# A change to a kernel

A Trainium2 kernel in Tile. Each change is traced through the code before it is run; then its result is given, and at the end why.

## The inputs

From the reference program:

~~~python
D_MODEL = 1024
BATCH = 1
SEQ = 2048
DEPTH = 1
D_MIX = D_MODEL
GLA_WIDTH = D_MIX // 2
GLA_HEADS = 4
GLA_DK = GLA_WIDTH // 2 // GLA_HEADS
GLA_DV = GLA_WIDTH // GLA_HEADS
GLA_RANK = 16
GLA_TAU = 16.0
GLA_CHUNK = 64
DSA_WIDTH = D_MIX - GLA_WIDTH
DSA_HEADS = 8
DSA_DH = DSA_WIDTH // DSA_HEADS
DSA_PATTERN = ((128, 1), (512, 4), (2048, 16))
DSA_BLOCK = 128
REL_BUCKETS = 32
REL_MAX_DIST = 2048
D_FF = 4 * D_MODEL
EPS = 1e-6
NEG = -1e30
IN_SPLITS = (
    GLA_HEADS * GLA_DK,
    GLA_HEADS * GLA_DK,
    GLA_WIDTH,
    GLA_WIDTH,
    GLA_RANK,
    DSA_WIDTH,
    DSA_WIDTH,
    DSA_WIDTH,
)
D_IN = sum(IN_SPLITS)
kernel_name = "hymba_gla_dilated_swa_block"
_drawn_inputs = setup_inputs
def setup_inputs(seed: int = 0) -> dict:
    key = jax.random.key(seed)
    ks = jax.random.split(key, 16)
    f32 = jnp.float32
    nrm = lambda k, shape, scale: jax.random.normal(k, shape, f32) * scale
    return {
        "x": jax.random.normal(ks[0], (BATCH, SEQ, D_MODEL), f32),
        "attn_norm_g": 1.0 + nrm(ks[1], (DEPTH, D_MODEL), 0.02),
        "w_in": nrm(ks[2], (DEPTH, D_MODEL, D_IN), D_MODEL ** -0.5),
        "gla_gate_w2": nrm(ks[3], (DEPTH, GLA_RANK, GLA_HEADS * GLA_DK), GLA_RANK ** -0.5),
        "gla_gate_b": nrm(ks[4], (DEPTH, GLA_HEADS * GLA_DK), 0.1),
        "gla_norm_g": 1.0 + nrm(ks[5], (DEPTH, GLA_WIDTH), 0.02),
        "rel_bias": nrm(ks[6], (REL_BUCKETS, DSA_HEADS), 0.1),
        "w_out": nrm(ks[7], (DEPTH, D_MIX, D_MODEL), D_MIX ** -0.5),
        "mlp_norm_g": 1.0 + nrm(ks[8], (DEPTH, D_MODEL), 0.02),
        "w_ff1": nrm(ks[9], (DEPTH, D_MODEL, D_FF), D_MODEL ** -0.5),
        "w_ff2": nrm(ks[10], (DEPTH, D_FF, D_MODEL), D_FF ** -0.5),
        "final_norm_g": 1.0 + nrm(ks[11], (D_MODEL,), 0.02),
    }
def setup_inputs(seed=0):
    import zlib
    import numpy as np
    out = dict(_drawn_inputs(seed))
    spreads = {}
    factors = {'attn_norm_g': 2.97,
     'gla_gate_b': 3.05,
     'gla_norm_g': 6.558,
     'rel_bias': 6.869,
     'mlp_norm_g': 10.689,
     'final_norm_g': 7.989}
    for name, (base, spread) in spreads.items():
        noise = np.random.default_rng([zlib.crc32(name.encode()), seed]).standard_normal(out[name].shape)
        drawn = base * np.exp(spread * noise) if base else spread * noise
        out[name] = __import__('jax').numpy.asarray(drawn.astype(out[name].dtype))
    for name, factor in factors.items():
        out[name] = (out[name] * factor).astype(out[name].dtype)
    return out
~~~

## The kernel

This version passes the check below. Parts that the changes do not touch are left out, as marked.

~~~python
import math
from contextlib import ExitStack
import numpy as np
import concourse.bass as bass
import concourse.tile as tile
from concourse import mybir
from concourse.masks import make_identity
F32 = mybir.dt.float32
FR = mybir.dt.float32r
I32 = mybir.dt.int32
AF = mybir.ActivationFunctionType
OP = mybir.AluOpType
AX = mybir.AxisListType
S = 2048
D = 1024
NT = S // 128
HT = NT // 2
CH = D // 128
FF = 4096
EPS = 1e-6
BIG = 3e38
NEG = 1e30
GQ, GK, GV, GR, DQ, DK, DV = 0, 256, 512, 1024, 1552, 2064, 2576
DIL = (1, 4, 16)
SLOT = 2112
AHEAD, LAG = 3, 2
OTHER = [7, 9, 10, 11, 12, 13] + [14 * k + n for k in (1, 2, 3) for n in (0, 8, 10, 11, 12, 13)]
G0, GE = 8, 56
BANKS = {"a": 2, "c": 3, "d": 2, "o": 1}
SUMS = """14 = a00 + a02
# ... lines 31 to 57 left out
SUMS = [line.split() for line in SUMS.splitlines()]
EARLY, LATE = 5, 12
SINGLE = {0: "a10", 1: "a13", 2: "a32", 22: "a01"}
PRODUCTS = """1 . =00 +01 | +11
# ... lines 62 to 86 left out
def _product(line):
    left, right = line.split("|")
    sign, chained, *parts = left.split()
    read = lambda w: (w[0], int(w[1]), int(w[2]))
    return float(sign), chained == "c", [read(w) for w in parts], [read(w) for w in right.split()]
PRODUCTS = [_product(line) for line in PRODUCTS.splitlines()]
NPH = len(PRODUCTS)
RESIDUAL = {(0, 1): 5, (3, 0): 6, (0, 0): 7, (1, 0): 8, (3, 1): 9, (2, 1): 10, (1, 1): 11, (2, 0): 14}
MADE = [int(w[0]) for w in SUMS if w[0][0] != "t"]
AT = {p: i for i, p in enumerate(MADE + list(SINGLE))}
def emit(tc, a, stop=99):
    nc = tc.nc
    V, A, G, T, SP = nc.vector, nc.scalar, nc.gpsimd, nc.tensor, nc.sync
    es = ExitStack()
    const = es.enter_context(tc.tile_pool(name="const", bufs=1))
    up = es.enter_context(tc.tile_pool(name="up", bufs=1))
    psum = es.enter_context(tc.tile_pool(name="psum", bufs=1, space=bass.MemoryType.PSUM))
    dram = es.enter_context(tc.tile_pool(name="dram", bufs=1, space=bass.MemoryType.DRAM))
    def ps(tag):
        return psum.tile([128, 512], F32, name="ps_" + tag, tag=tag, bufs=BANKS[tag])
    def slot(name, dt=F32, n=SLOT):
        return up.tile([128, SLOT], dt, name=name, tag="u", bufs=25)[:, :n]
    def view(t, shape):
        n = int(np.prod(shape))
        names = "abcd"[:len(shape)]
        return t[:, :n].rearrange(f"p ({' '.join(names)}) -> p {' '.join(names)}", **dict(zip(names, shape)))
    def bcast_row(ap, n):
        return bass.AP(tensor=ap.tensor, offset=ap.offset, ap=[[0, 128], [1, n]])
    def mm3(out, sh, sl, mh, ml, first, last, **kw):
        T.matmul(out, sh, mh, start=first, stop=False, **kw)
        T.matmul(out, sl, mh, start=False, stop=False, **kw)
        T.matmul(out, sh, ml, start=False, stop=last, **kw)
    def token_rows(ap, c, row, width=D):
        return bass.AP(tensor=ap.tensor, offset=ap.offset + c * 128 * row,
                       ap=[[row, 16], [16 * row, 8], [1, width]])
    A.preload_act_table_set("natural_log_exp_and_others")
    ident = const.tile([128, 128], F32, name="ident")
    make_identity(nc, ident)
    perm = const.tile([128, 128], F32, name="perm")
# ... lines 126 to 128 left out
    pair = const.tile([128, 2], F32, name="pair")
# ... lines 130 to 132 left out
    stats = const.tile([128, 48], F32, name="stats")
    gn = stats[:, 44:]
    stat_at = [0]
    def stat(n=1):
        if stat_at[0] + n > 44:
            stat_at[0] = 0
        s = stats[:, stat_at[0]:stat_at[0] + n]
        stat_at[0] += n
        return s
    def rstd_of(ssq, width, n=1, bias=eps):
        r = stat(n)
        A.activation(r, ssq, AF.Ln, bias=bias, scale=1.0 / width)
        A.activation(r, r, AF.Exp, scale=-0.5)
        return r
    def normed(src, dst, g):
        ss = stat()
        A.activation(dst, src, AF.Square, accum_out=ss)
        r = rstd_of(ss, D)
        V.scalar_tensor_tensor(dst, src, r, g, op0=OP.mult, op1=OP.mult)
    def split_transposed(src, dst, tags="cd"):
        for q in range(2):
            pv = view(ps(tags[q]), (4, 128))
            for k in range(4):
                T.transpose(pv[:, k, :], src[:, (4 * q + k) * 128:(4 * q + k + 1) * 128], ident)
            oh, ol = dst(q)
            A.activation(oh, pv, AF.Copy)
            V.tensor_tensor(ol, pv, oh.bitcast(F32), op=OP.subtract)
    def T_slots(name, n):
        return [[[view(slot(f"{name}{b}{q}{i}", FR), (4, 512)) for i in range(2)] for q in range(2)] for b in range(n)]
    def T_of(m, t):
        return lambda q: [m[t // 4][q][i][:, :, t % 4 * 128:t % 4 * 128 + 128] for i in range(2)]
    def T_at(m, c, b, cols=slice(0, 512)):
        return [m[b][c // 4][i][:, c % 4, cols] for i in range(2)]
    def log_sigmoid(e, p):
        A.activation(e, p, AF.Abs)
        A.activation(e, e, AF.Exp, scale=-1.0)
        A.activation(e, e, AF.Ln, bias=1.0)
        V.scalar_tensor_tensor(e, p, 0.0, e, op0=OP.min, op1=OP.subtract)
    gqD = dram.tile([2, 128, S], F32, name="gqD")
    gkD = dram.tile([2, 128, S], F32, name="gkD")
    gvD = dram.tile([S, 512], F32, name="gvD")
    srD = dram.tile([S, 512], F32, name="srD")
    glD = dram.tile([S, 256], F32, name="glD")
    qD = [dram.tile([128, 2, S], F32, name=f"qD{p}") for p in range(4)]
    kD = [dram.tile([128, 2, S], F32, name=f"kD{p}") for p in range(4)]
    vD = dram.tile([S, 512], F32, name="vD")
    vN = dram.tile([S, 512], F32, name="vN")
    boD = [[dram.tile([S, 132], F32, name=f"boD{p}_{b}") for b in range(2)] for p in range(4)]
    mixD = dram.tile([S, D], F32, name="mixD")
    hD = dram.tile([S, D], F32, name="hD")
    hTD = dram.tile([2, 7, 128, 4, 512], F32, name="hTD")
    actD = dram.tile([NPH, 128, 8, 2, 256], F32, name="actD")
    rowD = dram.tile([8, 3, 384], F32, name="rowD")
    rbD = [dram.tile([8, 128, 384], F32, name=f"rbD{d}") for d in range(3)]
    x2 = a["x"].rearrange("o s d -> (o s) d")
    misc = slot("misc", FR)
    gB = misc[:, :D].bitcast(F32)
    w2b, w2raw = misc[:, D + 512:D + 768], misc[:50, D + 768:D + 1024]
    gTs = [misc[:, D + 768 + 128 * i:D + 896 + 128 * i] for i in range(2)]
    small = const.tile([128, 96], F32, name="small")
    lows = [misc[:, 2 * D:2 * D + 50], small[:, :50].bitcast(FR)]
    GP = 1056
    xp, bp, acc = slot("xp"), slot("bp"), [slot("acc") for _ in range(3)]
# ... lines 196 to 198 left out
    def stage():
        stg_at[0] = (stg_at[0] + 1) % 4
        return stg_ring[:, stg_at[0]]
    groups = [("dv", DV, 256), ("gr", GR, 264), ("dq", DQ, 128), ("dk", DK, 128), ("dq", DQ + 256, 128),
              ("dk", DK + 256, 128), ("gq", GQ, 128), ("gk", GK, 128), ("gv", GV, 256)]
    NG = len(groups)
    scales = {"dq": -0.125, "gq": 0.125}
    order, linked = (1, 2, 5, 6, 3, 7, 4), (1, 2, 6, 5, 7, 3, 4)
    chained = lambda g: groups[g % NG][2] == 128
    jobs = [(g, j) for g in range(2 * NG) for j in (linked if chained(g) else order)]
    swapped = [False, False]
    for g in range(2, 2 * NG):
# ... lines 211 to 213 left out
    raws = [view(t, (2, 4, 264)) for t in raw_slots]
    combs = [slot("wcomb", FR) for _ in range(3)]
    TF = {j: [slot(f"tb{j}", FR) for _ in range(2 if j < 7 else 1)] for j in order}
    xt = slot("xt")
    TF[7].append(slot("wcomb", FR))
    TB = {j: [view(t, (4, 512)) for t in TF[j]] for j in order}
    xs = [t[:, D * q:D * q + D] for t in (xp, bp) for q in range(2)] + [c22[:, :D], last[:, :D]]
    xs += [xt[:, D * q:D * q + D] for q in range(2)]
    gD, wD = dram.tile([1, D], F32, name="gD"), dram.tile([17, 256], F32, name="wD")
    nTD = dram.tile([7, 128, 4, 512], F32, name="nTD")
    def raw_of(g, n):
        w = groups[g % NG][2]
        if w > 128:
            return raws[n][:, :, :, :w]
        return view(raw_slots[n][:, GP * (g % NG % 2):], (2, 4, 128))
    def load_w(g, n, k):
        if g < 2 * NG:
            _, c0, w = groups[g % NG]
            (SP if g < 2 or chained(g) else G).dma_start(raw_of(g, n)[:, k], w_in[:, 4 * k:4 * k + 4, c0 + n * w:c0 + n * w + w])
    def comb(at, w):
        t = view(combs[at % 3], (2, 4, max(w, 256)))
        return [t[:, q, :, :w] for q in range(2)]
# ... lines 236 to 239 left out
        kind, _, w = groups[g % NG]
# ... lines 241 to 268 left out
    FREE = {}
    for g in range(2 * NG):
        if not chained(g):
            FREE[g] = {5: [(0, 0)], 3: [(0, 1)], 4: [(1, 1)], 7: [(1, 0)]}
            if chained(g + 1):
# ... lines 274 to 276 left out
        else:
            FREE[g] = {1: [(0, 0)], 2: [(1, 0)], 3: [(0, 1)], 4: [(1, 1)]}
        for j in order:
            FREE[g].setdefault(j, [])
    def gate(glow, t):
        gT, l = gTs[t % 2], lows[t % 2]
        hi = bass.AP(tensor=l.tensor, offset=l.offset, ap=[*l.ap[:1], [33, 2], [1, 16]])
        A.activation(hi, glow[:, None, :].to_broadcast([128, 2, 16]), AF.Copy)
        V.tensor_tensor(l[:, 17:33], glow, l[:, 0:16].bitcast(F32), op=OP.subtract)
        pt = ps("d")
        T.transpose(pt[:50, :128], l.bitcast(F32), ident)
        V.tensor_copy(gT[:50], pt[:50, :128])
        gated.append(t)
    def gate_product(t):
        gT = gTs[t % 2]
        pg = ps("d")[:, :256]
        T.matmul(pg, gT, w2b, start=True, stop=True)
        e = stage()[:, :256]
        log_sigmoid(e, pg)
        SP.dma_start(glD[t * 128:t * 128 + 128], e)
    def outputs(g):
        if g == 0:
            return c11, c12, c21, CX
        return (c11, c22, c21, c12) if swapped[g] else (c11, c12, c21, c22)
    by_rows = lambda v: v.rearrange("p (c i r) -> p c r i", c=4, i=8)
    def finish(g, n, k, i, q=None):
# ... lines 303 to 305 left out
        if w == 128:
# ... lines 307 to 310 left out
            pr = (c0 - (DQ if kind == "dq" else DK)) // 128 + n
            lo, hi = c[:, :512], c[:, 512:1024].bitcast(FR)
            if q is None:
                q = lo
# ... lines 315 to 338 left out
    banks, held, behind, gated = [0], {}, [], []
    def bank():
        banks[0] += 1
        return ps("acao"[banks[0] % 4])
    first_w = [[combs[1], TF[7][1]], [combs[0], combs[2]]]
    def prep_block(n, k):
        w = view(first_w[n][k], (2, 4, 256))
        split(w[:, 0], w[:, 1], raws[n][:, k, :, :256])
    def block(n, k, t):
        i, e = t % 4, t % 2
        if k == e == 0:
            held["first", n, t] = bank()
        q = held["first", n, t - e][:, 256 * e:256 * e + 256]
        B = TB[((1, 2), (4, 3))[t // 4][k]]
        W = view(first_w[n][k], (2, 4, 256))
        tk = slice(i * 128, i * 128 + 128)
        for c in range(4):
            mm3(q, B[0][:, c, tk], B[1][:, c, tk], W[:, 0, c], W[:, 1, c], k == c == 0, k == 1 and c == 3)
    def taken(n, t):
        i = t % 4
        A.activation(outputs(0)[2 * n + t // 4][:, 256 * i:256 * i + 512], held["first", n, t], AF.Copy)
        for m in (i, i + 1):
            finish(0, n, t // 4, m)
    def product(at, i):
        g, j = jobs[at]
        kind, _, w = groups[g % NG]
# ... lines 365 to 370 left out
        B, W = TB[j], comb(at, w)
# ... lines 372 to 393 left out
            def done(*which, q=None):
                for t in range(i - e, i + 1):
                    for n, k in which:
                        finish(g, n, k, t, q)
# ... lines 398 to 448 left out
    def spread_bias(d, h):
        row = rowD[h:, d]
        tc.keep_in_program_order(
            SP.dma_start(rbD[d][h:h + 2].rearrange("h p n -> p h n"),
                         bass.AP(tensor=row.tensor, offset=row.offset, ap=[[0, 128], [3 * 384, 2], [1, 384]])))
    def split(hi, lo, src):
        A.activation(hi, src, AF.Copy)
        V.tensor_tensor(lo, src, hi.bitcast(F32), op=OP.subtract)
    def x_load(t, dst):
        SP.dma_start(dst, x2[t * 128:t * 128 + 128])
    X = {}
    def x_stat(t):
        ss = stat()
        A.activation(c12[:, :D], xs[t], AF.Square, accum_out=ss)
        r, X[t] = stat(), stat()
        V.tensor_scalar(r, ss, 1.0 / D, EPS, op0=OP.mult, op1=OP.add)
        G.tensor_tensor(X[t], r, mhalf, op=OP.pow)
    def x_scale(t, cs=slice(0, D)):
        V.scalar_tensor_tensor(xs[t][:, cs], xs[t][:, cs], X[t], CX[:, cs], op0=OP.mult, op1=OP.mult)
    def transposed(xt, last=None, pin=False, by=ident):
        out = []
        for q in range(2):
            pv = view(ps("cd"[q]), (4, 128))
            for k in range(4):
                of = xt[:, (4 * q + k) * 128:(4 * q + k + 1) * 128]
                ins = T.transpose(pv[:, k, :], last if last is not None and 4 * q + k == 7 else of, by)
                if pin and q + k == 0:
                    tc.keep_in_program_order(ins)
            out.append(pv)
        return out
    def parts(j, i):
        return [v[:, :, i * 128:i * 128 + 128] for v in TB[j]]
    def kept(t, pv):
        for q in range(2):
            A.activation(view(xs[t][:, 512 * q:], (4, 128)), pv[q], AF.Copy)
    def first_half(t, pv):
        i = t % 4
        if t < 4:
            split(*parts(1, i), pv[0])
            split(*parts(2, i), pv[1])
            return
        t1, t2 = [view(xs[t][:, 512 * q:], (4, 128)) for q in range(2)]
        split(*parts(4, i), pv[0])
        split(*parts(3, i), pv[1])
        V.tensor_tensor(t1, pv[0], view(xs[i], (4, 128)), op=OP.subtract)
        V.tensor_tensor(t2, pv[1], t1, op=OP.subtract)
    def sum_parts(i):
        for q in range(2):
            split(*parts(5 + q, i), view(xs[i + 4][:, 512 * q:], (4, 128)))
    def sixth_sum(i):
        b21, t2 = [view(xs[k][:, 512:], (4, 128)) for k in (i, i + 4)]
        V.tensor_tensor(b21, b21, t2, op=OP.subtract)
    def last_sums(i):
        b11, t2 = view(xs[i], (4, 128)), view(xs[i + 4][:, 512:], (4, 128))
        V.tensor_tensor(b11, t2, b11, op=OP.subtract)
# ... lines 504 to 531 left out
    def pin(ins, h):
        if h == 0:
            tc.keep_in_program_order(ins)
    def load_head(h):
        pr, hh = divmod(h, 2)
        t = pairs[h] = [slot("qs", FR, S)]
        pin(SP.dma_start(t[0].bitcast(F32), qD[pr][64 * hh:64 * hh + 64].rearrange("r d s -> (r d) s")), h)
        yield
        for part in range(2):
            t.append(slot(f"k{part + 1}", FR, S))
            rows = kD[pr][64 * hh:64 * hh + 64, part]
            pin(SP.dma_start(t[-1].bitcast(F32), bass.AP(tensor=rows.tensor, offset=rows.offset,
                                                         ap=[[2 * S, 64], [0, 2], [1, S]])), h)
            yield
    def reload(n):
        j, cs = order[n // 2], slice(1024 * (n % 2), 1024 * (n % 2) + 1024)
        t = (xp, bp)[n // 2 % 2][:, cs]
        SP.dma_start(t, nTD[j - 1].rearrange("p c s -> p (c s)")[:, cs])
        def rest():
            hi, lo = [v[:, cs] for v in TF[j]]
            tc.keep_in_program_order(A.activation(hi, t, AF.Copy))
            V.tensor_tensor(lo, t, hi.bitcast(F32), op=OP.subtract)
            if n + 4 < 14:
                back.append(reload(n + 4))
        return rest
# ... lines 557 to 581 left out
        def turned(t):
            return transposed(xs[t], by=perm)
        def both(n, t):
            for k in range(2):
                block(n, k, t)
# ... lines 587 to 686 left out
    wsD = {j: dram.tile([2, 128, 2, 2, 512], F32, name=f"wsD{j}") for j in (1, 12)}
    def split_wo():
        raw, pieces = view(slot("wsum"), (2, D)), view(slot("wsplit", FR), (2, 2, 512))
        for c in range(2):
            G.dma_start(raw[:, c], wo[:, c])
# ... lines 692 to 705 left out
    for at in range(7, len(jobs)):
        g = jobs[at][0]
        prep(at + 2)
        if at in (7 * NG - 7, 7 * NG - 6):
            back.extend(reload(2 * (at - 7 * NG + 7) + k) for k in range(2))
        for i in range(4 if groups[g % NG][2] > 128 else 1):
            ready = gated[:]
# ... lines 713 to 722 left out
        if at in OTHER:
# ... lines 724 to 731 left out
        if at in (len(jobs) - 13, len(jobs) - 10, len(jobs) - 9):
            next(heads)
        if at in (7 * NG + 3, 7 * NG + 5):
# ... lines 735 to 773 left out
    def pack_q(h, br, part):
        if part == 0:
            packed[h, br] = slot("qp", FR, S)
        src, dst = pairs[h][0], packed[h, br]
        if br == 1:
            dst = dst[:, 512 * part:512 * part + 512].rearrange("e (r i) -> e i r", r=4)
            src = src[:, 512 * part:512 * part + 512].rearrange("e (i r) -> e i r", r=4)
        else:
            dst = dst.rearrange("e (r i) -> e r i", r=16)[:, 4 * part:4 * part + 4]
            src = src.rearrange("e (i r) -> e r i", r=16)[:, 4 * part:4 * part + 4]
        G.tensor_copy(dst, src)
    def windows(br, n):
        step = (1, 4, 1)[br]
        if br == 2:
            return n, [0]
        return (n, [0]) if n < step else (n - step, [0, 1])
    def k_cols(t, br, first, n):
        if br == 0:
            return t[:, 128 * first:128 * first + 128 * n]
        if br == 1:
            b, r = divmod(first, 4)
            return t.rearrange("p (x r i) -> p r x i", r=4, i=8)[:, r, 16 * b:16 * b + 16 * n, :]
        return t.rearrange("p (x r i) -> p r x i", r=16, i=8)[:, first]
    turn = [0]
    ring = {}
    def work(name):
        i = ring.get(name, 0)
        ring[name] = (i + 1) % 4
        return ring[name + "s"][:, i]
    class Unit:
        def __init__(self, b, ns):
            self.b, self.ns = b, ns
            self.blocks = []
        def scores(self):
# ... lines 808 to 810 left out
            O = self.b.O
# ... lines 812 to 850 left out
        def values(self):
            hh = self.b.h % 2
            cols = slice(hh * 65, hh * 65 + 65)
            for i, (_, n, blk, first, last) in enumerate(self.blocks):
                if n % 4 == 0 and first:
                    self.b.opsum = view(ps("a"), (4, 65))
                T.matmul(self.b.opsum[:, n % 4], self.pt[:, i * 128:i * 128 + 128], self.b.v[:, blk, cols],
                         start=first, stop=last)
                if n % 4 == 3 and last:
                    V.tensor_copy(self.b.O[:, n - 3:n + 1, cols], self.b.opsum)
                yield
    class Branch:
        pass
    def store_branch(pr, br, O, half=1):
        dst = boD[pr][br - 1]
        if br == 1:
            bs = slice(2 * half, 2 * half + 2)
            issue_later(2 - half, dst.rearrange("(b p r) n -> p b (r n)", b=4, r=4)[:, bs],
                        O.rearrange("p (b r) n -> p b (r n)", b=4)[:, bs])
        else:
            issue_later(3, dst.rearrange("(p r) n -> p (r n)", r=16), O.rearrange("p r n -> p (r n)"))
    def combine_load(pr, half):
        ts, u = slice(8 * half, 8 * half + 8), slot("cmb")
        R = [view(u[:, 1056 * b:], (8, 132)) for b in range(2)]
        for b in range(2):
            SP.dma_start(R[b], boD[pr][b].rearrange("(t p) n -> p t n", p=128)[:, ts])
        return R
    def combine(pr, t0, n, loaded, X):
        ts = slice(t0, t0 + n)
        R = [outs[pr, 0][:, ts], *[r[:, t0 % 8:t0 % 8 + n] for r in loaded]]
        at = (small if t0 < 8 else gst["small"])[:, t0 // 4 % 2 * 48 if n == 4 else 0:]
        E, Z, M = view(at, (3, n, 2)), view(at[:, 6 * n:], (2, n, 2)), view(at[:, 10 * n:], (n, 2))
        nm = [r[:, :, 130:132] for r in R]
        den = [r[:, :, 0:130:129] for r in R]
        W = X if pr == 3 else G
# ... lines 886 to 915 left out
    def issue_later(n, *args):
        due.append((clock[0] + n, args))
    def issue(now):
        clock[0] = now
        for x in [x for x in due if x[0] <= now]:
            due.remove(x)
            SP.dma_start(*x[1])
# ... lines 923 to 949 left out
    def gla_load(t):
        if t < NT:
            tk = slice(t * 128, t * 128 + 128)
            SP.dma_start(gst["g"][t % 2], glD[tk])
            SP.dma_start(gst["gq"], gqD.rearrange("j p s -> p j s")[:, :, tk])
            SP.dma_start(gst["gk"], gkD.rearrange("j p s -> p j s")[:, :, tk])
    def gla_load_v(t):
        if t < NT:
            tk = slice(t * 128, t * 128 + 128)
            SP.dma_start(gst["gv"][t % 2], gvD[tk])
            SP.dma_start(gst["sr"][t % 2], srD[tk])
# ... lines 961 to 973 left out
    def gla_scores(t):
        em, pa = gst["em"][t % 2], view(ps("o"), (4, 128))
        for j in range(2):
            T.matmul(pa[:, 2 * j:2 * j + 2], em[:, j], gst["eq"][t % 2][:, j], start=True, stop=True)
        V.copy_predicated(gst["AT"], gst["cm"][:, None, :].to_broadcast([128, 4, 128]), pa)
# ... lines 979 to 1035 left out
    WO, WB = {}, {}
    def block_view(j, c):
        if (j, c // 2) not in WB:
            WB[j, c // 2] = view(slot(f"wb{j}", FR), (2, 2, 512))
        return [WB[j, c // 2][:, c % 2, i] for i in range(2)]
    def load_parts(j, h):
        t = slot(f"wb{j}", FR, 2048)
        WB[j, h] = view(t, (2, 2, 512))
        SP.dma_start(t.bitcast(F32), wsD[j][h].rearrange("p c i n -> p (c i n)"))
    def wo_part(j, c):
        if j in (2, 3):
            return [WO[c][:, i, 512 * (j - 2):512 * (j - 2) + 512] for i in range(2)]
        return block_view(j, c)
    def load_wo(c):
        if isinstance(c, tuple):
            load_parts(*c)
        else:
            raw = slot("woraw")[:, :D]
            SP.dma_start(raw, wo[:, c])
            w = WO[c - 4] = view(slot("wo", FR), (2, D))
            split(w[:, 0], w[:, 1], raw)
    wtD = dram.tile([4, 128, 2 * D], F32, name="wtD")
# ... lines 1058 to 1071 left out
    def mix_wo(c):
        raw = slot("wtraw")
        for k in range(2):
            SP.dma_start(raw[:, D * k:D * k + D], wtD[c, :, D * k:D * k + D])
        for k, j in ((1, 5), (3, 6), (2, 4), (0, 7)):
            split(*block_view(j, c), raw[:, 512 * k:512 * k + 512])
# ... lines 1078 to 1087 left out
    def alternate(*streams):
        streams = list(streams)
        while streams:
            for x in list(streams):
                if next(x, streams) is streams:
                    streams.remove(x)
    def before(b):
        pr, hh = divmod(b.h, 2)
        if (pr, b.br) not in outs:
            outs[pr, b.br] = view(slot(f"O{b.br}"), (NT, 132))
        b.head, b.O = pairs[b.h], outs[pr, b.br]
    def after(b):
        pr, hh = divmod(b.h, 2)
        if hh and b.br:
            store_branch(pr, b.br, b.O)
        if hh and pr < 3:
            vs[pr + 1, b.br] = load_v(pr + 1, b.br, lambda n, *f: at_unit(clock[0] + AHEAD + 1 + 2 * n, *f))
    units = []
    plan = {}
    def at_unit(n, *f):
        plan.setdefault(n, []).append(f)
    got, running = {}, {}
    def combine_at(pr, t0, n, at, steps):
        if at is not None:
            at_unit(at + AHEAD, lambda: got.update({(pr, t0 // 8): combine_load(pr, t0 // 8)}))
        def step():
            if (pr, t0) not in running:
                running[pr, t0] = combine(pr, t0, n, got[pr, t0 // 8], V if pr == 3 and t0 % 8 else G)
            next(running[pr, t0], None)
        for k in steps:
            at_unit(k + AHEAD, step)
    for pr in range(4):
# ... lines 1120 to 1122 left out
        for hh, br in seq:
# ... lines 1124 to 1140 left out
            elif hh:
                for n in range(0, NT, 4):
                    for w in (was, b):
                        units.extend(Unit(w, range(n + k, n + k + 2)) for k in (0, 2))
                for n, at in ((0, 8), (4, 15), (8, 14), (12, 18)):
                    combine_at(3, n, 4, first + 5 + n // 8 if n % 8 == 0 else None, [first + at + k for k in range(4)])
            was = b
    NU = len(units)
# ... lines 1149 to 1179 left out
    for _ in gla:
# ... lines 1181 to 1190 left out
    hb4 = [view(bb[:, 512 * q:], (4, 128)) for q in range(4)]
    rb, TF, TB = [], {}, {}
    norms = []
    def store_T(t, *which):
        half, i = t // HT, t % 4
        for j, q in which:
            SP.dma_start(hTD[half, j - 1][:, :, i * 128:i * 128 + 128], hb4[q] if isinstance(q, int) else q)
    def norm_row(h, t):
        ss = stat()
        A.activation(scr, h, AF.Square, accum_out=ss)
        r = rstd_of(ss, D)
        V.scalar_tensor_tensor(h, h, r, gM, op0=OP.mult, op1=OP.mult)
        k = t % HT // 4
        for q in range(2):
            pv = view(ps("c"), (4, 128))
            for c in range(4):
                T.transpose(pv[:, c], h[:, (4 * q + c) * 128:(4 * q + c + 1) * 128], ident)
            A.activation(hb4[2 * k + q], pv, AF.Copy)
        store_T(t, *(((1, 0), (2, 1)) if k == 0 else ((3, 3),)))
    def norm_sums(t, x):
        b11, b21, b12, b22 = hb4
        t2, t4, t3 = [view(v, (4, 128)) for v in (x[:, 0, :512], x[:, 0, 512:], x[:, 1, :512])]
        V.tensor_tensor(b12, b12, b11, op=OP.subtract)
        V.tensor_tensor(t2, b22, b12, op=OP.subtract)
        V.tensor_tensor(t4, b21, t2, op=OP.subtract)
        V.tensor_tensor(t3, t2, b11, op=OP.subtract)
        store_T(t, (5, b12), (6, t2), (4, t4), (7, t3))
    turns = [0]
    def token_pieces(half, first, pace):
        parts_at = {}
        for n in range(14):
            parts_at.setdefault(first + n * pace // 100, []).append(n)
        piece = lambda n: rb[n // 2 % 2][:, 1024 * (n % 2):1024 * (n % 2) + 1024]
        def load(n):
            if n < 14:
                SP.dma_start(piece(n), hTD[half, order[n // 2] - 1][:, 2 * (n % 2):2 * (n % 2) + 2].rearrange("p c s -> p (c s)"))
        def step(at):
            if at == first - 4:
                while len(rb) < 2:
                    rb.append(slot("rb"))
                for n in range(4):
                    load(n)
            for n in parts_at.get(at, ()):
                j = order[n // 2]
                if j not in TF:
                    TF[j] = [slot(f"hb{j}", FR) for _ in range(2)]
                    TB[j] = [view(v, (4, 512)) for v in TF[j]]
                cs = slice(1024 * (n % 2), 1024 * (n % 2) + 1024)
                split(*[v[:, cs] for v in TF[j]], piece(n))
                load(n + 4)
        return step
    tiles = [8 * half + i + 4 * k for half in range(2) for i in range(4) for k in range(2)]
    mxs, xhs = {}, {}
    def load_mix(p):
        if p < 8:
            u = mxs[p] = view(slot("mx"), (2, D))
            for e in range(2):
                t = tiles[2 * p + e]
                to = D - 128 if t < 8 else D
                for cs in (slice(0, 512), slice(512, to)) if p == 0 else (slice(0, to),):
                    SP.dma_start(u[:, e, cs], mixD[t * 128:t * 128 + 128, cs])
    def load_x(p, pin=False):
        if p < 8:
            u = xhs[p] = view(slot("xh"), (2, D))
            for e in range(2):
                t = tiles[2 * p + e]
                ins = SP.dma_start(u[:, e], x2[t * 128:t * 128 + 128])
                if pin:
                    tc.keep_in_program_order(ins)
    def mix_block(p, e, q, tag):
        t = tiles[2 * p + e]
        pv = view(ps(tag), (4, 128))
        for k in range(4):
            of = mxs[p][:, e, (4 * q + k) * 128:(4 * q + k + 1) * 128]
            T.transpose(pv[:, k], outs[3, 0][:, t, 1:129] if t < 8 and 4 * q + k == 7 else of, ident)
        return pv
    w1 = a["w_ff1"].rearrange("o (c p) n -> p (o c) n", p=128)
    NP = FF // 256
    order = (1, 2, 6, 5, 7, 3, 4)
    apart = [(g, j) for g in range(2) for j in order]
    mixed = [(0, 1), (0, 2), (0, 6), (1, 1), (0, 5), (1, 2), (0, 7), (1, 6), (0, 3), (1, 5), (0, 4), (1, 7), (1, 3), (1, 4)]
    jobs1 = [(g + n, j) for g in range(0, 2 * NP, 2) for n, j in (mixed if g in (0, NP - 2, NP) else apart)]
    raw1, combs1, acc1 = [], [], []
    def load_w1(g, halves=(0, 1)):
        if g < 2 * NP:
            if len(raw1) < 2:
                raw1.append(view(slot("w1raw"), (CH, 256)))
            g0 = g % NP * 256
            for k in halves:
                G.dma_start(raw1[g % 2][:, 4 * k:4 * k + 4], w1[:, 4 * k:4 * k + 4, g0:g0 + 256])
    def prep1(at):
        if at >= len(jobs1):
            return
        g, j = jobs1[at]
        if not combs1:
            combs1.extend(view(c[:, 1024 * q:], (2, 4, 128)) for c in [slot("w1comb", FR) for _ in range(2)]
                          for q in range(2))
        r = raw1[g % 2]
        (a11, a12), (a21, a22) = [[r[:, 4 * k:4 * k + 4, n * 128:n * 128 + 128] for k in range(2)] for n in range(2)]
        c = combs1[at % 4]
        split(c[:, 0], c[:, 1], {1: a11, 2: a12, 6: a11, 5: a21, 7: a11, 3: a12, 4: a22}[j])
        if j == 2:
            V.tensor_tensor(a21, a21, a22, op=OP.add)
            V.tensor_tensor(a11, a21, a11, op=OP.subtract)
            V.tensor_tensor(a12, a12, a11, op=OP.subtract)
        if j == 6:
            V.tensor_tensor(a11, a22, a11, op=OP.subtract)
        if j in (7, 4):
            load_w1(g + 2, (0,) if j == 7 else (1,))
    tags = list("acdcadco")
    def bank():
        tags.append(tags.pop(0))
        return ps(tags[-1])
    xs1, ring1, even, odd, sums1, banks = [], [], [], [], [], {}
    def act_block(name, cs):
        i, k = int(name[1]), int(name[2])
        t, lo = divmod(i, 2)
        return cs[k % 2][:, 2 * (k // 2) + t, 256 * lo:256 * lo + 256]
    def act_sums(half, q, cs, which):
        if not ring1:
            ring1.extend([view(slot("ring1"), (8, 256)), view(xs1[0][:, 1024:], (4, 256))])
        outs_, temps = ring1
        for name, _, x, op, y in which:
            at = MADE.index(int(name)) if name[0] != "t" else None
            value = lambda v: (act_block(v, cs) if v[0] == "a" else temps[:, int(v[1])] if v[0] == "t"
                               else outs_[:, MADE.index(int(v)) % 8])
            dst = temps[:, int(name[1])] if at is None else outs_[:, at % 8]
            V.tensor_tensor(dst, value(x), value(y), op=OP.add if op == "+" else OP.subtract)
            if at is not None and at % 2:
                SP.dma_start(actD[at - 1:at + 1, :, q, half].rearrange("r p s -> p r s"), outs_[:, at % 8 - 1:at % 8 + 1])
            yield
    def product1(at):
        g, j = jobs1[at]
        half, gh = divmod(g, NP)
        q, par = divmod(gh, 2)
        if not xs1:
            xs1.append(slot("xs1"))
        cs = even if par == 0 else odd
        if len(cs) < (2, 1)[par]:
            cs.append(view(slot("acc1"), (4, 512)))
        C4 = cs[q % len(cs)]
        X = xs1[0][:, 512 * par:512 * par + 512]
        c11, c12, c21, c22 = [C4[:, n] for n in range(4)]
        both = (even[q % len(even)], C4)
        if j in (1, 2, 5):
            banks[par, j] = bank()
        p = banks[par, {6: 1, 7: 1, 4: 1, 3: 5}.get(j, j)]
        B, W = TB[j], combs1[at % 4]
        for c in range(4):
            mm3(p, W[:, 0, c], W[:, 1, c], B[0][:, c], B[1][:, c], c == 0 and j in (1, 2, 5), c == 3,
                skip_group_check=True)
        def square(v):
            A.activation(v, v, AF.Relu)
            A.activation(v, v, AF.Square)
        def single(n):
            for r, name in SINGLE.items():
                if int(name[2]) % 2 == par and 2 * (int(name[2]) // 2) + int(name[1]) // 2 == n:
                    SP.dma_start(actD[AT[r], :, q, half], act_block(name, both))
        if j in (1, 6, 5):
            A.activation(c22 if j == 5 else X, p, AF.Copy)
        elif j == 2:
            V.tensor_tensor(c11, p, X, op=OP.add)
            square(c11)
            single(0)
        elif j == 7:
            V.tensor_tensor(c22, p, c22, op=OP.add)
            square(c22)
            single(3)
        elif j == 3:
            V.tensor_tensor(c12, p, X, op=OP.add)
            square(c12)
            single(1)
            if par:
                sums1.append(act_sums(half, q, both, SUMS[EARLY:LATE]))
        else:
            A.activation(c21, p, AF.Relu)
            A.activation(c21, c21, AF.Square)
            single(2)
            sums1.append(act_sums(half, q, both, SUMS[LATE:] if par else SUMS[:EARLY]))
    def some_sums(n=3):
        for _ in range(n):
            while sums1 and next(sums1[0], 0) == 0:
                sums1.pop(0)
    order = (1, 2, 6, 5, 7, 3, 4)
    combs0, raw0, held0 = [], [], {}
    def raw_block(p, e, q):
        if p < 8:
            if not raw0:
                raw0.append(view(slot("ar"), (4, 4, 128)))
            A.activation(raw0[0][:, 2 * e + q], mix_block(p, e, q, "c"), AF.Copy)
    def prep0(g):
        if g >= 56:
            return
        if not combs0:
            combs0.extend(view(c[:, 1024 * q:], (2, 4, 128)) for c in [slot("mcomb", FR) for _ in range(3)]
                          for q in range(2))
        a11, a12, a21, a22 = [raw0[0][:, n] for n in range(4)]
        j, c = order[g % 7], combs0[g % 6]
        split(c[:, 0], c[:, 1], {1: a11, 2: a12, 6: a11, 5: a21, 7: a11, 3: a12, 4: a22}[j])
        if j == 2:
            V.tensor_tensor(a21, a21, a22, op=OP.add)
            V.tensor_tensor(a11, a21, a11, op=OP.subtract)
            V.tensor_tensor(a12, a12, a11, op=OP.subtract)
        if j == 6:
            V.tensor_tensor(a11, a22, a11, op=OP.subtract)
    def row_done(p, e):
        t = tiles[2 * p + e]
        SP.dma_start(hD[t * 128:t * 128 + 128], xhs[p][:, e])
        norms.append((norm_row, xhs[p][:, e], t))
        if e:
            norms.append((norm_sums, t, xhs[p]))
    def next_norm():
        if norms:
            f, *args = norms.pop(0)
            f(*args)
    def product0(g):
        p, j = g // 7, order[g % 7]
        if j in (1, 2, 5):
            held0[j] = ps({1: "a", 2: "o", 5: "d"}[j])
        b = held0[{6: 1, 7: 1, 4: 1, 3: 5}.get(j, j)]
        c = combs0[g % 6]
        for k in range(4):
            mm3(b, c[:, 0, k], c[:, 1, k], *wo_part(j, k), k == 0 and j in (1, 2, 5), k == 3, skip_group_check=True)
        e, n = {1: (0, 0), 2: (0, 0), 6: (0, 1), 3: (0, 1), 5: (1, 1), 7: (1, 1), 4: (1, 0)}[j]
        x = xhs[p][:, e, 512 * n:512 * n + 512]
        V.tensor_tensor(x, b, x, op=OP.add)
        if j in (3, 4):
            row_done(p, j == 4)
    def plain_rows(p, e):
        m = view(slot("mT", FR), (2, CH, 128))
        for q in range(2):
            split(*[m[:, i, 4 * q:4 * q + 4] for i in range(2)], mix_block(p, e, q, "c"))
        return m
    load_mix(0)
    nxt = plain_rows(0, 0)
    for at in range(4):
        p, e = divmod(at, 2)
        m = nxt
        if at == 0:
            load_x(0, True)
            tc.keep_in_program_order(SP.dma_start(gM, bcast_row(a["mlp_norm_g"], D)))
        if at in (0, 2):
            nxt = plain_rows(p, 1)
            load_mix(p + 1)
            load_x(p + 1)
        if at == 1:
            nxt = plain_rows(1, 0)
        mix_wo(at)
        if at == 3:
            for n in range(4):
                raw_block(2, n % 2, n // 2)
            load_mix(3)
            for g in range(14, 16):
                prep0(g)
        b = [ps("ad"[e]), ps("ad"[e])]
        parts_ = 2 if at < 2 else 1
        for q in range(parts_):
            for n in range(2):
                for c in range(q * CH // parts_, (q + 1) * CH // parts_):
                    mm3(b[n], m[:, 0, c], m[:, 1, c], *wo_part(((1, 12), (2, 3))[c // 4][n], c % 4), c == 0, c == CH - 1)
                if q == parts_ - 1:
                    x = xhs[p][:, e, 512 * n:512 * n + 512]
                    V.tensor_tensor(x, b[n], x, op=OP.add)
        next_norm()
        row_done(p, e)
        if at == 3:
            prep0(16)
    half0, half1 = token_pieces(0, -6, 110), token_pieces(1, 7 * (NP - 2) + 3, 130)
    for g in range(14, 56):
        p, i = divmod(g, 7)
        prep0(g + 3)
        product0(g)
        if i in (0, 1, 5):
            next_norm()
        if i == 2:
            load_x(p + 1)
            raw_block(p + 1, 0, 0)
            raw_block(p + 1, 1, 0)
        if i == 3:
            raw_block(p + 1, 0, 1)
        if i == 4:
            raw_block(p + 1, 1, 1)
            load_mix(p + 2)
        half0(g - 56)
        if g in (49, 54):
            load_w1(int(g > 49))
        if g >= 54:
            prep1(g - 54)
    w2 = a["w_ff2"].rearrange("o (c p) n -> p (o c) n", p=128)
    out2 = a["out"].rearrange("o s d -> (o s) d")
    raw_a, comb_a, raw_b, comb_b, state, fin = [], [], [], [], [], {}
    LAST = 4 * NPH
    def load_a(n, by=SP):
        if n < 2 * NPH:
            p, k = divmod(n, 2)
            if len(raw_a) < 2:
                raw_a.append(view(slot("ra"), (4, 512)))
            by.dma_start(raw_a[n % 2], actD[AT[p], :, 4 * k:4 * k + 4].rearrange("p q h s -> p q (h s)"))
    def prep_a(n):
        if n >= LAST:
            return
        if len(comb_a) < 3:
            comb_a.append(view(slot("ca", FR), (2, 2, 512)))
        c, r = comb_a[n % 3], raw_a[n // 2 % 2][:, n % 2 * 2:n % 2 * 2 + 2]
        if PRODUCTS[n // 4][0] > 0:
            split(c[:, 0], c[:, 1], r)
        else:
            A.activation(c[:, 0], r, AF.Copy, scale=-1.0)
            V.scalar_tensor_tensor(c[:, 1], r, -1.0, c[:, 0].bitcast(F32), op0=OP.mult, op1=OP.subtract)
        if n % 2:
            wanted.append(n // 2 + 2)
    fetched, wanted = {}, []
    def w2_part(n, k, m):
        first = 8 * (n % 4) + 2 * (k % 2) + k // 2
        return w2[:, first:first + 5:4, 512 * m:512 * m + 512]
    def state_of(n):
        if len(state) < 2:
            state.extend(view(slot("bs"), (4, 512)) for _ in range(2))
        return state[n % 4 // 2][:, n % 2 * 2:n % 2 * 2 + 2]
    def fetch_b(n):
        if n >= LAST:
            return
        if not raw_b:
            raw_b.extend(view(v[:, 1024 * e:], (2, 512)) for v in [slot("rb2") for _ in range(2)] for e in range(2))
        fetched[n] = []
        for op, k, m in PRODUCTS[n // 4][2]:
            if op != "=":
                v = raw_b[turns[0] % 4]
                turns[0] += 1
                SP.dma_start(v, w2_part(n, k, m))
                fetched[n].append((op, v))
    def update_b(n, engines=None):
        if n >= LAST:
            return
        v = state_of(n)
        for op, k, m in PRODUCTS[n // 4][2]:
            if op == "=":
                SP.dma_start(v, w2_part(n, k, m))
        sums = fetched.pop(n)
        for e, (op, r) in enumerate(sums):
            (engines or ((G,), (V, V))[len(sums) - 1])[e].tensor_tensor(v, v, r, op=OP.add if op == "+" else OP.subtract)
    def prep_b(n):
        if n >= LAST:
            return
        if len(comb_b) < 3:
            comb_b.append(view(slot("cb", FR), (2, 2, 512)))
        v = comb_b[n % 3]
        split(v[:, 0], v[:, 1], state_of(n))
    def output(C, row, i, last=False):
        scr = fin["scr"][:, 512 * (i % 2):512 * (i % 2) + 512]
        ss, part = stat(2), stat()
        for n in range(2):
            A.activation(scr, C[n], AF.Square, accum_out=ss[:, n:n + 1])
            if n == 0:
                if last:
                    G.tensor_tensor(C[0], C[0], fin["g"][:, :512], op=OP.mult)
                A.activation(part, ss[:, 0:1], AF.Copy, bias=EPS, scale=1.0 / D)
        r = rstd_of(ss[:, 1:2], D, bias=part)
        V.scalar_tensor_tensor(C[1], C[1], r, fin["g"][:, 512:], op0=OP.mult, op1=OP.mult)
        if last:
            A.activation(C[0], C[0], AF.Copy, scale=r)
        else:
            V.scalar_tensor_tensor(C[0], C[0], r, fin["g"][:, :512], op0=OP.mult, op1=OP.mult)
        SP.dma_start(out2[row:row + 128, 512:], C[1])
# ... lines 1555 to 1557 left out
    for n, (_, _, _, targets) in enumerate(PRODUCTS):
        for _, k, m in targets:
            done_at[k] = n
    began = {}
    for n, (_, _, _, targets) in enumerate(PRODUCTS):
        for _, k, m in targets:
            began.setdefault((k, m), n)
    def begin(ph):
        if "g" not in fin and ph >= 2:
            v = slot("gf")
            fin["g"], fin["scr"] = v[:, :D], v[:, D:2 * D]
            SP.dma_start(fin["g"], bcast_row(a["final_norm_g"], D))
        for (k, m), n in RESIDUAL.items():
            if n == ph:
                for h in range(2):
                    G.dma_start(acc2[k, m][:, 2 * h:2 * h + 2],
                                h6[k // 2, k % 2, :, h, :, 512 * m:512 * m + 512], accum_op=OP.add)
# ... lines 1575 to 1588 left out
    def mm2(p, n, c, i, first):
        l, r = comb_a[n % 3], comb_b[n % 3]
        tk = slice(i * 128, i * 128 + 128)
        mm3(p, l[:, 0, c, tk], l[:, 1, c, tk], r[:, 0, c], r[:, 1, c], first and n % 4 == 0 and c == 0,
            n % 4 == 3 and c == 1, skip_group_check=True)
    for at in range(len(jobs1)):
# ... lines 1595 to 1597 left out
        if at in (1, 2, 4):
# ... lines 1599 to 1616 left out
    for ph, (_, chained, _, _) in enumerate(PRODUCTS):
        if not chained:
            held2[ph % 2] = [ps(t) for t in ("acdc", "adco")[ph % 2]]
        P = held2[ph % 2]
        for k in range(4):
# ... lines 1622 to 1624 left out
            update_b(n + 4)
            if n + 6 not in fetched:
                fetch_b(n + 6)
            prep_a(n + 2)
# ... lines 1629 to 1633 left out
            if ph < NPH - 1 or k < 2:
                for c in range(2):
                    for i in range(4):
                        mm2(P[i], n, c, i, not chained)
        left = P
    for i in range(4):
# ... lines 1640 to 1644 left out
def _order():
    r, i = np.divmod(np.arange(128), 8)
    return 16 * i + r
def _buckets(dist):
    n = np.maximum(dist, 0)
    large = 16 + (np.log(np.maximum(n, 1) / 16) / math.log(2048 / 16) * 16).astype(np.int32)
    return np.where(n < 16, n, np.minimum(large, 31)).astype(np.int32)
# ... lines 1652 to 1665 left out
_INS = ["x", "attn_norm_g", "w_in", "gla_gate_w2", "gla_gate_b", "gla_norm_g", "rel_bias", "w_out",
        "mlp_norm_g", "w_ff1", "w_ff2", "final_norm_g"]
def build(nc, inputs, stop=99):
    arrays, aps = {}, {}
    for name in _INS:
        arrays[name] = np.ascontiguousarray(inputs[name])
    arrays.update(_constants())
    for name, v in arrays.items():
        aps[name] = nc.dram_tensor(name, v.shape, mybir.dt.from_np(v.dtype), kind="ExternalInput").ap()
    aps["out"] = nc.dram_tensor("out", (1, S, D), F32, kind="ExternalOutput").ap()
    with tile.TileContext(nc, schedule_with_timeline_sim=True) as tc:
        emit(tc, aps, stop)
    return arrays
def kernel(**inputs):
    import concourse.bacc as bacc
    from concourse.bass_utils import run_bass_kernel_spmd
    nc = bacc.Bacc("TRN2", target_bir_lowering=False, num_devices=1)
    arrays = build(nc, inputs)
    r = run_bass_kernel_spmd(nc, [arrays], core_ids=[0])
    return r.results[0]["out"]
~~~

## The check

Each version is built for the chip and then run in the instruction-level simulator with its race detector on. The run must end, and the outputs must be finite and agree with the reference within bounds. A version can fail by a data race, a semaphore race, a deadlock, NaN or inf, wrong values, a read of memory that it has not written, or a refusal by the build. The simulator fills memory that was never written with NaN and refuses most reads of bytes that still belong to an earlier tile. Tile gives a tile its slot at its first write; tiles of one tag take their slots in the order in which the code first writes them, while other ready work may be reordered; a deadlock over slots is found when the kernel is built. The race detector takes semaphore waits and drains, with what follows from them, as order. Queue order serves between TensorE's matmuls and transposes, except in the row-tile case below; on another engine it does not order a compute instruction's write after an earlier compute instruction's read, whatever the distance. It also counts as data races, when nothing orders them, two engines on one PSUM bank and 32-partition quadrant, reads included; two matmuls from different row tiles of one tiling mode into one bank and quadrant; and two Pool instructions in which different Q7 cores both read or both write the same 16 partitions, the cores being counted from each operand's start partition. A wait on an engine's compute instruction covers its earlier compute instructions. Most reads of SBUF or PSUM bytes last written under another tensor's name are refused, padding included.

## Change 1, to the kernel above

~~~diff
--- before.py
+++ after.py
@@ -1270,7 +1270,7 @@
     apart = [(g, j) for g in range(2) for j in order]
     mixed = [(0, 1), (0, 2), (0, 6), (1, 1), (0, 5), (1, 2), (0, 7), (1, 6), (0, 3), (1, 5), (0, 4), (1, 7), (1, 3), (1, 4)]
     jobs1 = [(g + n, j) for g in range(0, 2 * NP, 2) for n, j in (mixed if g in (0, NP - 2, NP) else apart)]
-    raw1, combs1, acc1 = [], [], []
+    raw1, acc1 = [], []
     def load_w1(g, halves=(0, 1)):
         if g < 2 * NP:
             if len(raw1) < 2:
@@ -1282,12 +1282,9 @@
         if at >= len(jobs1):
             return
         g, j = jobs1[at]
-        if not combs1:
-            combs1.extend(view(c[:, 1024 * q:], (2, 4, 128)) for c in [slot("w1comb", FR) for _ in range(2)]
-                          for q in range(2))
         r = raw1[g % 2]
         (a11, a12), (a21, a22) = [[r[:, 4 * k:4 * k + 4, n * 128:n * 128 + 128] for k in range(2)] for n in range(2)]
-        c = combs1[at % 4]
+        c = combs0[(at + 56) % 6]
         split(c[:, 0], c[:, 1], {1: a11, 2: a12, 6: a11, 5: a21, 7: a11, 3: a12, 4: a22}[j])
         if j == 2:
             V.tensor_tensor(a21, a21, a22, op=OP.add)
@@ -1335,7 +1332,7 @@
         if j in (1, 2, 5):
             banks[par, j] = bank()
         p = banks[par, {6: 1, 7: 1, 4: 1, 3: 5}.get(j, j)]
-        B, W = TB[j], combs1[at % 4]
+        B, W = TB[j], combs0[(at + 56) % 6]
         for c in range(4):
             mm3(p, W[:, 0, c], W[:, 1, c], B[0][:, c], B[1][:, c], c == 0 and j in (1, 2, 5), c == 3,
                 skip_group_check=True)
@@ -1472,7 +1469,7 @@
             raw_block(p + 1, 1, 1)
             load_mix(p + 2)
         half0(g - 56)
-        if g in (49, 54):
+        if g in (49, 53):
             load_w1(int(g > 49))
         if g >= 54:
             prep1(g - 54)
~~~

### Trace

1. The diff, in order.
 - `raw1, combs1, acc1` loses `combs1`.
 - `prep1` no longer makes two `w1comb` tiles (tag "u", FR, four half-slot views) and writes `combs0[(at + 56) % 6]` instead.
 - `product1` reads `W` from that same index.
 - `load_w1(1)` moves from g = 54 to g = 53, touching the second `w1raw` tile of tag "u" and a Pool-queue load.

2. Names and shapes. `combs0` is extended in `prep0` as `view(c[:, 1024 * q:], (2, 4, 128))` over three `mcomb` slots, giving six views. The first `prep0(14)` comes at `at == 3`, before any `prep1`. The removed views had the same shape, the same dtype FR and the same half-slot layout, so `split` and `mm3` get equal operands. `prep1` writes each view before `product1` reads it, under the `mcomb` name. Nothing unwritten is read there.

3. Ring positions: does `prep1` overwrite a view still to be multiplied? `prep0(g + 3)` stops at 56, so the last is g = 55 in view 55 % 6 = 1, prepared in trip g = 52. At trip g = 54, after `product0(54)` (view 0), `prep1(0)` writes view 56 % 6 = 2, last read by `product0(50)`. At g = 55, `prep1(1)` writes view 3, last read by `product0(51)`. A middle trip, at = 100, uses 156 % 6 = 0 in both functions; the last, at = 223, uses 279 % 6 = 3 in both. The next use of a view is six products away, where it was four. Overlap within the ring closes; Tile supplies the waits, since all accesses are ordinary tile accesses.

4. The moved load: does `load_w1(1)` at g = 53 touch bytes early? Only `raw1[1]`, a fresh tile; `prep1(0)` at g = 54 is group 0 and reads `raw1[0]`. With `jobs1` beginning in `mixed`, group 1 is first prepared at at = 3. No conflict; only the position of one first write in tag "u" changes.

5. Slots of tag "u": `bufs=25`. Previously the `mcomb` tiles ended with `product0(55)`. Now their last access is in `product1(223)`, so three tiles live through the whole of the first feed-forward phase, where two `w1comb` tiles lived. Does one more fit?

6. Tiles that are live together in that phase:
 - `hb`: seven j, two each, kept in `TF` for both halves: 14.
 - `rb`: `while len(rb) < 2`, one list shared by `half0` and `half1`: 2.
 - `w1raw`: 2, reused through `load_w1(g + 2)`.
 - combinations: 3 `mcomb` (before: 2 `w1comb`).
 - `xs1`: 1.
 - `acc1`: `(2, 1)[par]`, two even and one odd: 3.
 - `ring1`: 1; its temporaries lie in `xs1`.
 The sum is 14 + 2 + 2 + 3 + 1 + 3 + 1 = 26. The earlier version comes to exactly 25.

7. Can one of the 26 end before the last is first written? `rb` is the earliest candidate. `half1` has first = 7 · 14 + 3 = 101, so its loads start at 97 and its pieces end at 101 + 13 · 130 // 100 = 117 by the step numbering. `hb`, `w1raw`, `mcomb`, `xs1` and `acc1` are used to the end of `jobs1`, and `ring1` to the last sums. Among the late first writes are `odd` at gh = 1, `ring1` with the first sums, and the second `even` tile at gh = 2. These fall in about the first 28 jobs, far before 117.

8. Could the scheduler finish `rb` early by reordering? The `half1` pieces are split into the same `TF[j]` tiles, so each must follow the half-0 products that read them, up to group 15. Those products reuse the PSUM banks from `bank()`, which are freed only after the writes into `acc1` (`c11`, `c12`, `c21`, `c22`) that read them. A copy into the tile without a slot cannot run, banks run out, and the products that would let `half1` proceed and release `rb` stay behind it. Slots being taken in code order gives no way around. This is a closed cycle.

9. Lines 1595 to 1616 are left out and may add tiles such as `ra` later; they can only raise the count. The tail of the earlier phase (`wb`, `xh`, `ar`) also ends before this point and offers no spare slot.

10. Weighing. The ring indices, operands and the earlier load hold. The lifetime of the third `mcomb` tile does not: 26 tiles must share 25 slots, on every schedule. The forecast is a slot deadlock, found at build time.

Verdict before the run: it deadlocks (chance of passing: 4 in 100).

### Result

The version deadlocked.

~~~text
DeadlockException: Deadlock detected!
Tile acc1_11359 (needed by I-11707, InstTensorTensor from kernel.py::1349) is waiting for a slot of tag 'u' of pool 'up' (bufs=25); all of that tag's slots are held by acc1_11337, acc1_11440, hb1_11219, hb1_11220, hb2_11258, hb2_11259, hb3_11503, hb3_11504, hb4_11542, hb4_11543, hb5_11352, hb5_11353, hb6_11304, hb6_11305, hb7_11430, hb7_11431, mcomb_10137, mcomb_10138, mcomb_10139, rb_11099, rb_11100, ring1_11602, w1raw_11183, w1raw_11279, xs1_11336.
If the tiles on a line above must be live at the same time, raise bufs= for their tag or give some of them another tag.
  line 1680, in kernel: arrays = build(nc, inputs)
  line 1673, in build: with tile.TileContext(nc, schedule_with_timeline_sim=True) as tc:
~~~

## Trying a fix

Step 6 found it. The waiting acc1_11359 is the second even tile; the 25 holders include mcomb_10137, mcomb_10138 and mcomb_10139. Index (at + 56) % 6 keeps the third `mcomb` alive. The feed-forward ring must use two of those tiles, leaving `prep0` its six views.

~~~diff
--- before.py
+++ after.py
@@ -1285,5 +1285,5 @@
         r = raw1[g % 2]
         (a11, a12), (a21, a22) = [[r[:, 4 * k:4 * k + 4, n * 128:n * 128 + 128] for k in range(2)] for n in range(2)]
-        c = combs0[(at + 56) % 6]
+        c = combs0[at % 4]
         split(c[:, 0], c[:, 1], {1: a11, 2: a12, 6: a11, 5: a21, 7: a11, 3: a12, 4: a22}[j])
         if j == 2:
@@ -1333,5 +1333,5 @@
             banks[par, j] = bank()
         p = banks[par, {6: 1, 7: 1, 4: 1, 3: 5}.get(j, j)]
-        B, W = TB[j], combs0[(at + 56) % 6]
+        B, W = TB[j], combs0[at % 4]
         for c in range(4):
             mm3(p, W[:, 0, c], W[:, 1, c], B[0][:, c], B[1][:, c], c == 0 and j in (1, 2, 5), c == 3,
~~~

Views 4 and 5, the third tile, end with `product0(53)`, so 25 tiles remain for 25 slots. `prep1(0)` overwrites view 0 after `product0(54)`, and `prep1(1)` view 1 after `product0(55)`; Tile orders both. The later ring keeps its old distance of four. The earlier `load_w1(1)` puts `w1raw` before `hb6`, an order the failing build already got past. The remaining risk lies in left-out allocations, with no slack in the count. Chance of passing: 91 in 100.

The patched version passed the check.

The pass confirms that ending the third `mcomb` tile with `product0(53)` is enough, and that the earlier `load_w1(1)` fits; the patched version was not run on a chip. The patch cures the fault. It does add nearer waits than the failing version had: `prep1(0)` now follows the reads of `product0(54)` instead of `product0(50)`, and `prep1(1)` those of `product0(55)` instead of `product0(51)`. It gives up part of the change: the later ring has four views again, and the third tile is not carried over. Neither index edit was tested alone.

## Why change 1 failed

The deciding rule comes from the code, `bufs=25` against the lifetimes, and the message confirms it: once all 25 slots are held, a new tile of tag "u" can take one only when an earlier tile of that tag has ended. Before the change all of `mcomb` had ended by `product0(55)`, and the two `w1comb` tiles filled the count exactly.

On a chip. The build stops while the instructions are being ordered, so no program exists and nothing reaches a chip.

The trace in hindsight. The forecast was right, and so was the cause. Step 6 decided it: its 26 tiles, and 25 before the change, recount correctly. The ring numbers of step 3 (views 2, 3, 0 and 3) and the 97, 101 and 117 of step 7 also recount. The result settles the doubt of step 7: both `rb` tiles are among the holders, so none ended early. Step 8, on the banks, is an argument from printed lines that the message does not itself show. Step 9 rested on left-out lines, but none of the holders comes from them. The pass of the patched version bears out the count: with one tile fewer in the later phase the build ends.

To carry over. When a change lets tiles of one phase serve the next instead of new ones, count all tiles of the shared tag live together in the later phase, and compare the count with `bufs`; reusing three tiles in place of two costs a slot.
